# A change to a kernel

A Trainium2 kernel in raw Bass. Each change is traced through the code before it is run; then its result is given, and at the end why.

## The inputs

From the reference program:

~~~python
D_MODEL = 1024
BATCH = 1
SEQ = 256
DEPTH = 2
GRID_W = 64
CTX_LEN = 256
N_MOD = 9
NA_HEADS = 8
HEAD_DIM = 64
NA_WIDTH = NA_HEADS * HEAD_DIM
NA_KH = 8
NA_KW = 16
POOL_GROUPS = 4
POOL_CH = 128
POOL_WIDTH = POOL_GROUPS * POOL_CH
POOL_WINDOWS = (2, 4, 8, 16)
MIX_WIDTH = NA_WIDTH + POOL_WIDTH
IN_WIDTH = 3 * NA_WIDTH + POOL_WIDTH
D_FF = 2816
ROPE_THETA = 10000.0
ROPE_PAIRS = HEAD_DIM // 4
RMS_EPS = 1e-6
NEG_INF = -1e30
DEPTH_2 = 4
CHUNK = 64
N_MIXERS = 3
N_GLA = (DEPTH_2 + 2) // 3
N_MLA = (DEPTH_2 + 1) // 3
N_CONV = DEPTH_2 // 3
ALPHA = (2 * DEPTH_2) ** 0.25
BETA = (8 * DEPTH_2) ** -0.25
LN_EPS = 1e-5
PLE_DIM = 256
D_FF_2 = 4 * D_MODEL
MAX_OFFSET = 4096
GLA_HEADS = 4
GLA_DK = D_MODEL // 2 // GLA_HEADS
GLA_DV = D_MODEL // GLA_HEADS
GLA_GATE_RANK = 16
GLA_TAU = 16.0
GLA_HK = GLA_HEADS * GLA_DK
GLA_HV = GLA_HEADS * GLA_DV
GLA_SPLITS = [GLA_HK, 2 * GLA_HK, 2 * GLA_HK + GLA_HV, 2 * GLA_HK + GLA_HV + D_MODEL]
MLA_HEADS = 8
MLA_NOPE = 128
def setup_inputs(seed=0):
    out = dict(first_inputs(seed))
    for name, value in second_inputs(seed + 1).items():
        if name != "x":
            out[name + "_2"] = value
    return out
def setup_inputs(seed=0):
    import zlib
    import numpy as np
    out = dict(_drawn_inputs(seed))
    spreads = {}
    factors = {'b_mod': 3.867,
     'na_rpb': 8.0,
     'pool_scale': 3.437,
     'gla_b_gate_2': 7.887,
     'gla_norm_g_2': 8.0,
     'mla_q_norm_2': 8.0,
     'mla_kv_norm_2': 8.0}
    for name, (base, spread) in spreads.items():
        noise = np.random.default_rng([zlib.crc32(name.encode()), seed]).standard_normal(out[name].shape)
        drawn = base * np.exp(spread * noise) if base else spread * noise
        out[name] = __import__('jax').numpy.asarray(drawn.astype(out[name].dtype))
    for name, factor in factors.items():
        out[name] = (out[name] * factor).astype(out[name].dtype)
    return out
~~~

## The kernel

This version passes the check below. Parts that the changes do not touch are left out, as marked.

~~~python
from contextlib import ExitStack
import numpy as np
import concourse.bass as bass
from concourse import mybir
F32 = mybir.dt.float32
F32R = mybir.dt.float32r
I32 = mybir.dt.int32
ALU = mybir.AluOpType
ACT = mybir.ActivationFunctionType
AX = mybir.AxisListType
P = 128
D = 1024
DK = D // P
T = 256
TT = 2 * T
# ... lines 16 to 18 left out
D_FF = 2816
FT = D_FF // P
GRID_W = 64
ROWS = T // GRID_W
NA_HEADS, HEAD_DIM, NA_KH, NA_KW = 8, 64, 8, 16
NA_WIDTH = NA_HEADS * HEAD_DIM
POOL_WINDOWS = (2, 4, 8, 16)
ROPE_PAIRS = HEAD_DIM // 4
NEG = -1e30
ALPHA = (2 * DEPTH_2) ** 0.25
CHUNK = 64
GLA_HEADS, GLA_DK, GLA_DV, GLA_RANK, GLA_TAU = 4, 128, 256, 16, 16.0
# ... lines 31 to 34 left out
RAW, CUT = 4, 2
SC = 256
# ... lines 37 to 42 left out
        self.sem, self.n = sem, 0
# ... lines 44 to 49 left out
        self.a_ready = None
        self.x_ready = None
        self.rows = None
        self.lag = (0, 0)
        self.root = None
        self.turned, self.projected, self.project_slot, self.project_banks = 0, 0, 0, ()
# ... lines 56 to 84 left out
class Signals:
    def __init__(self, sems):
# ... lines 87 to 102 left out
        self.scored = Signal(sems["scored"])
# ... lines 104 to 106 left out
        self.inverted = Signal(sems["inverted"])
# ... lines 108 to 113 left out
def constants():
    c = {}
    tok = np.arange(T)
    inv = (10000.0 ** (-np.arange(ROPE_PAIRS) / ROPE_PAIRS)).astype(np.float32)
# ... lines 118 to 128 left out
    eye_row = np.eye(GRID_W, dtype=np.float32)[::-1]
    c["na_flip"] = np.kron(np.eye(P // GRID_W, dtype=np.float32), eye_row)
    col = np.arange(GRID_W)
    start = np.clip(col - NA_KW // 2, 0, GRID_W - NA_KW)
    valid = (col[None] >= start[:, None]) & (col[None] < start[:, None] + NA_KW)
    m = np.where(valid, 0.0, NEG).astype(np.float32)
    c["na_mask"] = np.concatenate([m, m], 0)
    def counts(length):
        t = np.arange(length)
        out = np.zeros((len(POOL_WINDOWS), length), np.float32)
        for g, w in enumerate(POOL_WINDOWS):
            out[g] = np.clip(t - w // 2 + w, 0, length) - np.clip(t - w // 2, 0, length)
        return np.broadcast_to((1.0 / out).astype(np.float32)[None], (P,) + out.shape).copy()
# ... lines 142 to 148 stand in the diff
    q, k = np.arange(T)[:, None] // CHUNK, np.arange(T)[None] // CHUNK
    m = np.where(k <= q, 0.0, NEG).astype(np.float32)
    c["mla_mask"] = m.reshape(2, P, T).transpose(1, 0, 2).copy()
    half = MLA_ROPE // 2
    f = (10000.0 ** (-np.arange(half) * (2.0 / MLA_ROPE))).astype(np.float32)
    sign = np.where((np.arange(P) // half) % 2 == 0, -1.0, 1.0)
    c["mla_freq"] = np.stack([np.tile(f, P // half), sign.astype(np.float32)], 1).astype(np.float32)
    c["eye"] = np.eye(P, dtype=np.float32)
    c["mod_sum"] = np.tile(np.eye(P // 4, 2, dtype=np.float32), (4, 1))
    return c
VECTORS = (
    ("b_mod", DEPTH * N_MOD * DK), ("norm_g", DEPTH * 6 * DK), ("pool_scale", DEPTH * 4),
    ("gla_b_gate_2", 2 * GLA_HEADS), ("gla_norm_g_2", 2 * 2), ("mla_q_norm_2", 2), ("mla_kv_norm_2", 2),
    ("ln_g_2", DEPTH_2 * 2 * DK), ("ln_b_2", DEPTH_2 * 2 * DK), ("conv_w_2", 3 * DK), ("c", DK), ("c_ctx", DK),
)
COL = {}
# ... lines 165 to 167 left out
def build(nc, A, out, upto=99):
    with ExitStack() as ctx:
        def sb(name, shape, dt=F32, scope=ctx):
            return scope.enter_context(nc.sbuf_tensor(name, shape, dt))
# ... lines 172 to 179 left out
        a_hi = sb("a_hi", [P, DK, TT], F32R)
        a_lo = sb("a_lo", [P, DK, TT], F32R)
# ... lines 182 to 184 left out
        tmp_g = sb("tmp_g", [P, 2, TT])
        tmp_y = sb("tmp_y", [P, 2, TT])
        r_tmp = sb("r_tmp", [P, TT])
# ... lines 188 to 192 left out
        eye = sb("eye", [P, P])
        ones = sb("ones", [P, P])
# ... lines 195 to 198 left out
        stat = sb("stat", [P, 24])
        banks = ctx.enter_context(nc.psum_tensor("bank", [P, 8, 512], F32))
        bank = [banks[:, i, :] for i in range(8)]
# ... lines 202 to 218 left out
        with ExitStack() as h:
# ... lines 220 to 222 left out
            bias = sb("bias", [P, 2, NA_HEADS, T], F32, h)
            prob = sb("prob", [P, 2, 2, TT], F32, h)
            probT = sb("probT", [P, 2, 2, TT], F32, h)
        with ExitStack() as h:
            rows_in = sb("rows_in", [P, 4, P], F32, h)
            x_in = sb("x_in", [P, 2, 2, D], F32, h)
            zero_pad = sb("zero_pad", [P, 127], F32, h)
            m_first = sb("m_first", [P, 2 * FIRST_MODS, 4, SC], F32, h)
        with ExitStack() as h:
            qg = sb("qg", [P, GLA_HEADS, T], F32, h)
            kg = sb("kg", [P, GLA_HEADS, T], F32, h)
            v_g = sb("v_g", [P, 2, D], F32, h)
            L = sb("decay_sum", [P, GLA_HEADS, T], F32, h)
            e_l = sb("e_l", [P, GLA_HEADS, T], F32, h)
            e_end = sb("e_end", [P, GLA_HEADS, T], F32, h)
            e_pos = sb("e_pos", [P, GLA_HEADS, T], F32, h)
            e_neg = sb("e_neg", [P, GLA_HEADS, T], F32, h)
            q_low = sb("q_low", [P, GLA_HEADS, T], F32, h)
# ... lines 241 to 247 stand in the diff
            w_gate = sb("w_gate", [GLA_RANK, GLA_HEADS * P], F32, h)
# ... lines 249 to 256 stand in the diff
            qr = sb("qr", [P, 8, T], F32, h)
            qs = sb("qs", [P, 8, T], F32, h)
            kn = sb("kn", [P, 8, T], F32, h)
            v_m = sb("v_m", [P, 2, 8 * MLA_V], F32, h)
            kr = sb("kr", [P, 2, T], F32, h)
            c_in = sb("c_in", [P, 4, T], F32, h)
            cos_m = sb("cos_m", [P, T], F32, h)
            sin_m = sb("sin_m", [P, T], F32, h)
            mask_m = sb("mask_m", [P, 2, T], F32, h)
            prob_m = sb("prob_m", [P, 2, 2, T], F32, h)
# ... lines 267 to 289 left out
        def walk(who, e):
# ... lines 291 to 321 left out
            def load(n, i, step, src, kt=DK, width=SC, view=None):
                if not sp:
                    return
                dst = w_raw[:, n % RAW, 0:kt, 0:width] if view is None else view(w_raw[:, n % RAW, :, :])
# ... lines 326 to 331 left out
                e.dma_start(dst, s).then_inc(landed[n % RAW], 16)
            def cut(m, i=None, step=0, halves=(0, 1)):
                if total and m >= total[0]:
                    return
                for half in halves:
                    c = slice(half * P, half * P + P)
                    raw, hi, lo = w_raw[:, m % RAW, :, c], cut_slot(w_hi, m)[:, :, c], cut_slot(w_lo, m)[:, :, c]
                    if act:
# ... lines 340 to 343 left out
                        e.activation(hi, raw, ACT.Copy).then_inc(S.hi_ready.sem, 1)
                    if dve:
                        e.wait_ge(S.hi_ready.sem, val(2 * m + half + 1, i, 2 * step))
                        e.tensor_tensor(lo, raw, hi.bitcast(F32), ALU.subtract).then_inc(S.lo_ready.sem, 1)
# ... lines 348 to 386 left out
            def mod_rows(i, j, per):
# ... lines 388 to 408 left out
                if dve:
# ... lines 410 to 412 left out
                    e.tensor_copy(at.rows[:, j % 2, :], b).then_inc(S.mod_rows.sem, 1)
            def mod_turn(i, j, per):
# ... lines 415 to 423 left out
                if act:
                    e.wait_ge(S.mod_turned.sem, val(count + 1, i, per))
                    for m in range(2):
                        e.activation(part(mod[:], 2 * (t + m), i, 4 * per, 2), b[:, 2 * m:2 * m + 2], ACT.Identity,
                                     bias=part(cols[:], COL["b_mod"] + t + m, i, 2 * per, 1)).then_inc(S.mod_done.sem, 1)
# ... lines 429 to 448 left out
            def gemm(w, kgs, pairs, per, rhs, evict, by, mod_per=0, first_col=0, sums=None, between=None, after=None):
# ... lines 450 to 462 left out
                def body(i, start):
                    for p in range(start * per, (start + 1) * per):
                        n = at.slot + p * each
                        b = bank[2 * (p % 2):2 * (p % 2) + 2]
                        for g, (k0, kt) in enumerate(kgs):
                            if mod_per:
                                mod_rows(i, p * mod_per + g, per * mod_per)
                            col = first_col + p * SC
# ... lines 471 to 517 left out
            def gate_up(w, t0, pairs, n, mod_per):
# ... lines 519 to 529 left out
                def body(i, p0, per):
                    for p in range(p0, p0 + per):
                        first = ready if p == 0 and i is None else None
                        s = base.slot + p * each - 1
                        for half in range(2):
# ... lines 535 to 537 left out
                            col = half * D_FF + t0 * P + p * SC
                            load(s, i, step, lambda: wm[:, :, col:col + SC] if i is None
                                 else wm[:, :, bass.ds(e.snap(i * (per * SC) + col), SC)])
                            if pe:
                                by, b0 = (S.dve_evicted, base.d) if half else (S.act_evicted, base.a)
# ... lines 543 to 573 left out
            def to_z(n, add=False):
                def evict(i, p, per, used, b, ms):
                    for m in ms:
                        dst = part(z_f, (2 * p + m) * TT, i, 2 * per * TT, n)
# ... lines 578 to 584 left out
            def copy_to(flat, width, n, scale=1.0, func=ACT.Copy):
                def evict(i, p, per, used, b, ms):
                    if act:
                        for m in ms:
                            e.wait_ge(S.slot_used.sem, used(m))
                            e.activation(part(flat, (2 * p + m) * width, i, 2 * per * width, n), b[m][:, 0:n],
                                         func, scale=scale).then_inc(S.act_evicted.sem, 1)
# ... lines 592 to 628 left out
            def group_sums(dst, src, n, start, stop):
                w = n // 4
                for g in range(4):
                    mm = e.matmul(dst[32 * g:32 * g + 32, 0:w], ones[:, 0:32], src[:, g * w:g * w + w], start=start, stop=stop)
                mm.then_inc(S.pe.sem, 1)
            def spread(dst, small, n):
                w = n // 4
                for g in range(4):
                    mm = e.matmul(dst[:, g * w:g * w + w], picks[:, g, :], small[:, 0:w], start=True, stop=True)
                mm.then_inc(S.pe.sem, 1)
# ... lines 639 to 689 left out
            def inverse_root(n, scale, eps, to=7):
                small = r_tmp[:, 0:n // 4]
# ... lines 692 to 706 left out
            def vec(name, row, n=1):
                return cols[:, COL[name] + row:COL[name] + row + n]
# ... lines 709 to 728 left out
            def pre_norm(layer, g_row, chunk, n, summed=False):
# ... lines 730 to 739 left out
                scaled, done = {}, {}
# ... lines 741 to 804 left out
            def attention(pairs, keys, biased, bias, scores, values, p_buf, pt_buf, out_at, finish):
# ... lines 806 to 826 left out
                for t in range(U + 3):
                    if pe:
# ... lines 829 to 839 left out
                        if 0 <= t - 2 < U:
# ... lines 841 to 846 left out
                            for kb, m in order:
                                rows, col = out_at(q, m)
# ... lines 849 to 998 left out
            def rope_na():
                base_p, base_d = S.pe.n, S.dve.n
# ... lines 1001 to 1041 left out
            def pool_products(layer, n):
                base_p, base_a, base_d = S.pe.n, S.act.n, S.dve.n
                for g in range(4):
                    b = bank[6 + g % 2][:, 0:n]
                    scale = vec("pool_scale", layer * 4 + g)
# ... lines 1047 to 1063 left out
            def mix(layer, last):
# ... lines 1065 to 1090 left out
                base_p, base_d = S.pe.n, S.dve.n
# ... lines 1092 to 1136 left out
            def e_border():
                if not pool:
                    border()
# ... lines 1140 to 1142 left out
            def cut_x():
                done = {}
# ... lines 1145 to 1157 left out
            def product_norm(w, kgs, rhs, row):
# ... lines 1159 to 1171 left out
                far, root, quarter = bank[5][:, 0:T], bank[4][:, 0:T], T // 4
                mean_s, mean_2, small = (tmp_y[:, 1, T:T + quarter], tmp_y[:, 1, T + quarter:T + 2 * quarter], r_tmp[:, 0:quarter])
                summed, shifted, squared, powered = {}, {}, {}, {}
# ... lines 1175 to 1273 left out
                for p in range(4):
                    b = bank[2 * (p % 2):2 * (p % 2) + 2]
                    for g, (k0, kt) in enumerate(kgs):
# ... lines 1277 to 1295 left out
                        if p == 1 and g == 0:
                            if act:
                                e.wait_ge(S.pe.sem, S.pe.n)
                                e.activation(centre, centre_sum, ACT.Copy, scale=4.0).then_inc(S.act.sem, 1)
# ... lines 1300 to 1331 left out
                if act:
                    e.wait_ge(S.pe.sem, of_mean)
                    e.activation(mean_s, mean[:, 0:quarter], ACT.Copy).then_inc(S.act.sem, 1)
# ... lines 1335 to 1341 left out
                def centre_tile(k):
                    if dve:
                        e.tensor_tensor(tile(k), tile(k), far, ALU.subtract).then_inc(S.dve.sem, 1)
                    S.dve.n += 1
                    centred[k] = S.dve.n
                if dve:
# ... lines 1348 to 1351 left out
                    e.tensor_tensor(small, power[:, 0:quarter], mean_2, ALU.subtract).then_inc(S.dve.sem, 1)
                S.dve.n += 2
                if act:
                    e.wait_ge(S.dve.sem, S.dve.n)
                    e.activation(small, small, ACT.Sqrt, bias=stat[:, 1:2]).then_inc(S.act.sem, 1)
                S.act.n += 1
                if dve:
                    e.wait_ge(S.act.sem, S.act.n)
                    e.reciprocal(small, small).then_inc(S.dve.sem, 1)
# ... lines 1361 to 1365 left out
                rooted = S.pe.n
                centred, scaled, done = {}, {}, {}
# ... lines 1368 to 1372 left out
                if dve:
                    e.wait_ge(S.pe.sem, rooted)
                for k in range(DK + 1):
                    if k < DK:
# ... lines 1377 to 1381 left out
                        if act:
                            e.wait_ge(S.dve.sem, S.dve.n)
                            e.activation(a_hi[:, k, 0:T], tile(k), ACT.Identity, bias=vec("ln_b_2", row + k)).then_inc(S.act.sem, 1)
                            e.activation(xt[:, k, 0:T], tile(k), ACT.Identity, bias=vec("ln_b_2", row + k)).then_inc(S.act.sem, 1)
                        S.act.n += 2
                        scaled[k] = S.act.n - 1
                    if k:
                        m = k - 1
                        if dve:
                            e.wait_ge(S.act.sem, scaled[m])
                            e.scalar_tensor_tensor(out=a_lo[:, m, 0:T], in0=tile(m), scalar=vec("ln_b_2", row + m),
                                                   in1=a_hi[:, m, 0:T].bitcast(F32), op0=ALU.add, op1=ALU.subtract).then_inc(S.dve.sem, 1)
# ... lines 1394 to 1399 left out
            def mlp(i):
                base = Counts(a=S.act_evicted.n, d=S.dve_evicted.n, h=S.hidden_hi.n, l=S.hidden_lo.n)
                def squared_relu(i, p, per, used, b, ms):
                    if act:
                        for m in ms:
                            e.wait_ge(S.slot_used.sem, used(m))
                            e.wait_ge(S.dve_evicted.sem, val(base.d + 2 * p - 1 + m, i, 2 * per))
                            e.activation(tmp_g[:, m, 0:T], b[m][:, 0:T], ACT.Relu).then_inc(S.act_evicted.sem, 1)
                    if dve:
                        for m in ms:
# ... lines 1410 to 1412 left out
                            e.tensor_tensor(tmp_y[:, m, 0:T], tmp_g[:, m, 0:T], tmp_g[:, m, 0:T], ALU.mult).then_inc(S.dve_evicted.sem, 1)
# ... lines 1414 to 1420 left out
                    e.wait_ge(S.act.sem, S.act.n)
                    e.wait_ge(S.dve.sem, S.dve.n)
                product_norm(A["mlp_w2_2"][i], [(8 * g, 8) for g in range(4)],
                             lambda k: (h_hi_f[:, k * T:k * T + T], h_lo_f[:, k * T:k * T + T]), (i * 2 + 1) * DK)
            def wide_slot(src, kt, width, tiles, go_on=True, later=None):
                n = at.slot
                view = lambda t: t.rearrange("p k c -> p (k c)")[:, 0:kt * width].rearrange("p (k c) -> p k c", c=width)
                load(n, None, 0, lambda: src, view=view)
                if pe:
                    e.wait_ge(S.lo_ready.sem, 2 * n + 2)
# ... lines 1431 to 1440 stand in the diff
            p_in, p_hi, p_lo, pj = xt[:, 0:2, T:TT], a_hi[:, 0:2, T:TT], a_lo[:, 0:2, T:TT], xt[:, :, T:TT]
            def ple_load(i):
                if pool:
                    side_wait()
                    border()
                side_load(p_in, A["p_2"][i, 0].rearrange("(b p) d -> p b d", p=P))
            def ple_turn():
                base_p = S.pe.n
                for k in range(2):
# ... lines 1450 to 1458 left out
                    if act:
                        e.wait_ge(S.pe.sem, base_p + k + 1)
                        e.activation(p_hi[:, k, :], b, ACT.Copy).then_inc(S.act.sem, 1)
                    S.act.n += 1
                    if dve:
                        e.wait_ge(S.act.sem, S.act.n)
                        e.tensor_tensor(p_lo[:, k, :], b, p_hi[:, k, :].bitcast(F32), ALU.subtract).then_inc(S.dve.sem, 1)
# ... lines 1466 to 1468 left out
            def ple_project(i, order, later=None):
                at.project_slot, at.project_banks = at.slot, order
                if pe:
                    e.wait_ge(S.dve.sem, at.turned)
                wide_slot(matrix(A["ple_w_proj_2"][i]), 2, D,
                          [(bank[order[m // 2]][:, (m % 2) * T:(m % 2) * T + T],
                            lambda hi, lo, k, m=m: (hi[:, k, m * P:m * P + P], lo[:, k, m * P:m * P + P], p_hi[:, k, :], p_lo[:, k, :]))
                           for m in range(8)], False, later)
            def ple_keep():
                ahead(at.project_slot, None, 0)
                for j in range(4):
                    if act:
                        e.wait_ge(S.slot_used.sem, 2 * at.project_slot + 2)
                        e.activation(pj[:, 2 * j:2 * j + 2, :], bank[at.project_banks[j]][:, :].rearrange("p (m t) -> p m t", t=T),
                                     ACT.Copy).then_inc(S.act.sem, 1)
                S.act.n += 4
                at.projected = S.act.n
            def ple(i):
# ... lines 1487 to 1489 left out
                def gated(i, p, per, used, b, ms):
                    for m in ms:
                        if act:
                            e.wait_ge(S.slot_used.sem, used(m))
                            e.wait_ge(S.dve_evicted.sem, base.d + 2 * p - 1 + m)
                            e.activation(tmp_g[:, m, 0:T], b[m][:, 0:T], ACT.Sigmoid).then_inc(S.act_evicted.sem, 1)
                        if dve:
                            t = 2 * p + m
                            e.wait_ge(S.act_evicted.sem, base.a + t + 1)
                            e.tensor_tensor(tmp_y[:, m, 0:T], tmp_g[:, m, 0:T], pj[:, t, :], ALU.mult).then_inc(S.dve_evicted.sem, 1)
                            e.wait_ge(S.dve_evicted.sem, base.d + t + 1)
                            e.tensor_tensor(xt[:, t, 0:T], xt[:, t, 0:T], tmp_y[:, m, 0:T], ALU.add).then_inc(S.dve.sem, 1)
# ... lines 1502 to 1509 left out
            def a_from(src, made, used):
                base_a, base_d = S.act.n, S.dve.n
                for k in range(DK):
                    if act:
                        if k == 0:
                            e.wait_ge(S.slot_used.sem, 2 * used)
                        e.wait_ge(S.dve.sem, made(k))
                        e.activation(a_hi[:, k, 0:T], src(k), ACT.Copy).then_inc(S.act.sem, 1)
                    if dve:
                        e.wait_ge(S.act.sem, base_a + k + 1)
                        e.tensor_tensor(a_lo[:, k, 0:T], src(k), a_hi[:, k, 0:T].bitcast(F32), ALU.subtract).then_inc(S.dve.sem, 1)
                at.a_ready = {k: (S.dve, base_d + k + 1) for k in range(DK)}
                S.act.n += DK
                S.dve.n += DK
# ... lines 1524 to 1530 left out
            def gla(j, i):
# ... lines 1532 to 1542 left out
                def decays():
# ... lines 1544 to 1563 left out
                    if act:
                        e.wait_ge(S.pe.sem, S.pe.n)
                        for h in range(GLA_HEADS):
                            e.activation(e_l[:, h, :], bank[4 + h % 2][:, (h // 2) * T:(h // 2) * T + T], ACT.Identity,
                                         bias=vec("gla_b_gate_2", j * GLA_HEADS + h)).then_inc(S.act.sem, 1)
# ... lines 1569 to 1598 left out
                    one("dve", lambda: e.tensor_tensor(flat(e_pos), flat(kg), flat(e_pos), ALU.mult))
                    yield
                    one("dve", lambda: e.tensor_copy(g_end[:, :].unsqueeze(2), ch(e_l)[:, :, CHUNK - 1:CHUNK]))
                    one("dve", lambda: e.tensor_tensor(flat(e_l), flat(qg), flat(e_l), ALU.mult))
                    one("dve", lambda: e.tensor_tensor(flat(e_end), flat(kg), flat(e_end), ALU.mult))
                steps = decays()
                gemm(w, [(0, DK)], 2, 2, a_op(T), copy_to(flat(qg), T, T, GLA_DK ** -0.5), S.act_evicted, between=steps)
                ple_turn()
                gemm(w, [(0, DK)], 2, 2, a_op(T), copy_to(flat(kg), T, T), S.act_evicted, first_col=hk, between=steps)
                token_major(w, 2 * hk, 4, T, lambda t, s: v_g[:, t, s * SC:(s + 1) * SC], between=steps)
                gemm(w, [(0, DK)], 4, 4, a_op(T), copy_to(flat(r_gate), T, T, 1.0, ACT.Silu), S.act_evicted, first_col=2 * hk + D,
                     between=steps)
                for _ in steps:
# ... lines 1612 to 1722 stand in the diff
                return qg[:, t, :] if t < 4 else kg[:, t - 4, :]
            TWO_PI = (6.28125, 0.0019350051879882812, 3.019916050561733e-07)
            def mla_angles():
                if dve or act:
                    side_wait()
                one("dve", lambda: e.tensor_scalar(ang[:, 0, :], pos_i[:, :], freq[:, 0:1], None, ALU.mult))
                for dst, quarter in ((cos_m, 0.25), (sin_m, 0.0)):
                    r = ang[:, 1, :]
                    one("dve", lambda: e.tensor_scalar(r, ang[:, 0, :], 1.0 / (2 * np.pi), quarter, ALU.mult, ALU.add))
                    one("dve", lambda: e.tensor_copy(pos_i[:, :], r))
                    one("dve", lambda: e.scalar_tensor_tensor(out=r, in0=pos_i[:, :], scalar=-TWO_PI[0], in1=ang[:, 0, :], op0=ALU.mult, op1=ALU.add))
                    one("dve", lambda: e.scalar_tensor_tensor(out=r, in0=pos_i[:, :], scalar=-TWO_PI[1], in1=r, op0=ALU.mult, op1=ALU.add))
                    one("dve", lambda: e.scalar_tensor_tensor(out=r, in0=pos_i[:, :], scalar=-TWO_PI[2], in1=r, op0=ALU.mult, op1=ALU.add))
# ... lines 1736 to 1741 left out
            def mla(j, i):
# ... lines 1743 to 1760 left out
                if act:
                    e.wait_ge(S.slot_used.sem, 2 * at.slot)
                    e.activation(kr[64:128, 0, :], bank[4][64:128, 0:T], ACT.Copy).then_inc(S.act.sem, 1)
                    e.activation(kr[64:96, 1, :], bank[4][96:128, 0:T], ACT.Copy).then_inc(S.act.sem, 1)
                    e.activation(kr[96:128, 1, :], bank[4][64:96, 0:T], ACT.Copy).then_inc(S.act.sem, 1)
                S.act.n += 3
                e_border()
                for c, name in enumerate(("mla_q_norm_2", "mla_kv_norm_2")):
# ... lines 1769 to 1776 left out
                    for t in range(2):
# ... lines 1778 to 1782 left out
                        if act:
                            e.wait_ge(S.dve.sem, S.dve.n)
                            e.activation(a_hi[:, k, 0:T], c_in[:, k, :], ACT.Copy).then_inc(S.act.sem, 1)
                        S.act.n += 1
                        if dve:
                            e.wait_ge(S.act.sem, S.act.n)
                            e.tensor_tensor(a_lo[:, k, 0:T], c_in[:, k, :], a_hi[:, k, 0:T].bitcast(F32), ALU.subtract).then_inc(S.dve.sem, 1)
# ... lines 1790 to 1793 left out
                low = slice(64, 128)
# ... lines 1795 to 1803 left out
                for half in range(2):
                    tiles, b0 = [], 4 * half
# ... lines 1806 to 1811 left out
                    for h in range(4):
                        hh, b = half * 4 + h, bank[b0 + h]
                        if act:
                            e.wait_ge(S.slot_used.sem, 2 * at.slot)
                            e.activation(qn[:, hh, :], b[:, 0:T], ACT.Copy, scale=MLA_SCALE).then_inc(S.act.sem, 1)
                            e.activation(qr[64:128, hh, :], b[64:128, T:TT], ACT.Copy, scale=MLA_SCALE).then_inc(S.act.sem, 1)
                        if dve:
                            e.wait_ge(S.act.sem, S.act.n + 2)
                            e.tensor_scalar(qs[64:96, hh, :], b[96:128, T:TT], MLA_SCALE, None, ALU.mult).then_inc(S.dve.sem, 1)
                            e.tensor_scalar(qs[96:128, hh, :], b[64:96, T:TT], MLA_SCALE, None, ALU.mult).then_inc(S.dve.sem, 1)
# ... lines 1822 to 1827 left out
                for half in range(2):
                    b0 = 4 * half
# ... lines 1830 to 1839 left out
                    for x in range(2):
                        if act:
                            e.wait_ge(S.slot_used.sem, 2 * at.slot)
                            e.activation(kn[:, half * 4 + 2 * x:half * 4 + 2 * x + 2, :],
                                         bank[b0 + x][:, :].rearrange("p (m t) -> p m t", t=T), ACT.Copy).then_inc(S.act.sem, 1)
                    S.act.n += 2
                    for t in range(2):
                        if dve:
                            e.wait_ge(S.slot_used.sem, 2 * at.slot)
                            e.tensor_copy(v_m[:, t, half * 512:half * 512 + 512], bank[b0 + 2 + t][:, :]).then_inc(S.dve.sem, 1)
# ... lines 1850 to 1865 left out
            def conv(j, i):
# ... lines 1867 to 1883 left out
                base, out_of = S.dve.n, S.dve_evicted.n
                def taps():
                    for k in range(DK):
                        for tap in range(3):
                            x, f = cu[:, k, tap:tap + T], vec("conv_w_2", tap * DK + k)
                            if dve and tap == 0:
                                e.wait_ge(S.dve_evicted.sem, out_of + k + 1)
                                e.tensor_scalar(cc[:, k, :], x, f, None, ALU.mult).then_inc(S.dve.sem, 1)
                            elif dve:
                                e.wait_ge(S.dve.sem, base + 4 * k + tap)
                                e.scalar_tensor_tensor(out=cc[:, k, :], in0=x, scalar=f, in1=cc[:, k, :], op0=ALU.mult,
                                                       op1=ALU.add).then_inc(S.dve.sem, 1)
# ... lines 1896 to 1906 left out
            def finish():
                border()
                base_p, base_d = S.pe.n, S.dve.n
# ... lines 1910 to 1997 left out
~~~

## The check

Each version is built for the chip and then run in the instruction-level simulator with its race detector on. The run must end, and the outputs must be finite and agree with the reference within bounds. A version can fail by a data race, a semaphore race, a deadlock, NaN or inf, wrong values, a read of memory that it has not written, or a refusal by the build. The simulator fills memory that was never written with NaN and refuses most reads of bytes that still belong to an earlier tile. The race detector takes semaphore waits and drains, with what follows from them, as order. Queue order serves between TensorE's matmuls and transposes, except in the row-tile case below; on another engine it does not order a compute instruction's write after an earlier compute instruction's read, whatever the distance. It also counts as data races, when nothing orders them, two engines on one PSUM bank and 32-partition quadrant, reads included; two matmuls from different row tiles of one tiling mode into one bank and quadrant; and two Pool instructions in which different Q7 cores both read or both write the same 16 partitions, the cores being counted from each operand's start partition. A wait on an engine's compute instruction covers its earlier compute instructions. Most reads of SBUF or PSUM bytes last written under another tensor's name are refused, padding included.

## Change 1, to the kernel above

~~~diff
--- before.py
+++ after.py
@@ -142,7 +142,7 @@
     c["pool_row"], c["pool_ctx"] = counts(GRID_W), counts(T)
     s, t = np.arange(CHUNK)[:, None], np.arange(CHUNK)[None]
     low = (t >= s).astype(np.float32)
-    c["gla_low"], c["gla_up"] = np.concatenate([low, low]), np.concatenate([1 - low, 1 - low])
+    c["gla_low"], c["gla_up"] = (np.kron(np.eye(2, dtype=np.float32), m) for m in (low, 1 - low))
     first = np.ones((P, GLA_HEADS * T), np.float32)
     first[:, ::CHUNK] = 0.0
     c["gla_carry"] = first
@@ -241,7 +241,6 @@
             k_low = sb("k_low", [P, GLA_HEADS, T], F32, h)
             k_tok = sb("k_tok", [P, 2, GLA_HEADS, P], F32, h)
             state = sb("state", [P, GLA_HEADS, GLA_DV], F32, h)
-            sc_g = sb("sc_g", [P, 2, GLA_HEADS, CHUNK], F32, h)
             w_glr = sb("w_glr", [P, DK, GLA_RANK], F32, h)
             g_end = sb("g_end", [P, GLA_HEADS * 4], F32, h)
             g_rank = sb("g_rank", [GLA_RANK, T], F32, h)
@@ -249,8 +248,8 @@
         with ExitStack() as h:
             sb("region_h_2", [P, 16 * 1024], F32, h)
             r_gate = sb("r_gate", [P, DK, T], F32, h)
-            g_low = sb("g_low", [P, CHUNK], F32, h)
-            g_up = sb("g_up", [P, CHUNK], F32, h)
+            g_low = sb("g_low", [P, P], F32, h)
+            g_up = sb("g_up", [P, P], F32, h)
             g_carry = sb("g_carry", [P, GLA_HEADS * T], F32, h)
         with ExitStack() as h:
             qn = sb("qn", [P, 8, T], F32, h)
@@ -1431,10 +1430,12 @@
                     hi, lo = view(cut_slot(w_hi, n)), view(cut_slot(w_lo, n))
                     for j, (dst, ops) in enumerate(tiles):
                         if later and j == later[0]:
-                            e.wait_ge(later[1].sem, later[2])
+                            later[1]()
                         for k in range(kt):
                             mm = three(dst, *ops(hi, lo, k), k == 0, k == kt - 1)
                     mm.then_inc(S.slot_used.sem, 2)
+                elif later:
+                    later[1]()
                 if go_on:
                     ahead(n, None, 0)
                 at.slot += 1
@@ -1612,111 +1613,166 @@
                     pass
                 e_border()
                 fetch_table(ACT.Sqrt)
+                half_rows = lambda c: slice((c % 2) * CHUNK, (c % 2 + 1) * CHUNK)
+                head_part = lambda b0, h: bank[b0 + h // 2][:, (h % 2) * T:(h % 2) * T + T]
+                states = {1: state, 2: q_low, 3: k_low}
+                scores = L[:, :, :].rearrange("p h t -> p (h t)").rearrange("p (b h t) -> p b h t", b=2, h=GLA_HEADS)
+                four = lambda b: b.rearrange("p (h t) -> p h t", t=P)
+                mask = lambda m: m[:, :].unsqueeze(1).to_broadcast([P, GLA_HEADS, P])
                 if pe:
-                    for c in range(4):
-                        rows, tok = slice((c % 2) * CHUNK, (c % 2 + 1) * CHUNK), slice(c * CHUNK, (c + 1) * CHUNK)
-                        for h in range(GLA_HEADS):
-                            col = (c // 2 * GLA_HEADS + h) * CHUNK
-                            e.matmul(bank[6][rows, col:col + CHUNK], k_low[:, h, tok], q_low[:, h, tok], start=True, stop=True)
-                            mm = e.matmul(bank[7][rows, col:col + CHUNK], e_pos[:, h, tok], e_neg[:, h, tok], start=True, stop=True)
-                    mm.then_inc(S.pe.sem, 1)
                     for b in range(2):
                         for h in range(GLA_HEADS):
-                            mm = e.transpose(bank[4 + b][:, h * P:h * P + P], e_end[:, h, b * P:b * P + P], eye[:, :])
+                            mm = e.transpose(bank[2 + b][:, h * P:h * P + P], e_end[:, h, b * P:b * P + P], eye[:, :])
                     mm.then_inc(S.pe.sem, 1)
-                S.pe.n += 2
+                S.pe.n += 1
+                keys_turned = S.pe.n
+                if act:
+                    e.wait_ge(S.pe.sem, keys_turned)
+                    for b in range(2):
+                        e.activation(k_tok[:, b, :, :].rearrange("p h d -> p (h d)"), bank[2 + b][:, :], ACT.Copy).then_inc(S.act.sem, 1)
+                S.act.n += 2
+                keys_kept = S.act.n
+                scored = []
+                for b in range(2):
+                    tok = slice(b * P, b * P + P)
+                    if pe:
+                        for h in range(GLA_HEADS):
+                            e.matmul(bank[4 + b][:, h * P:h * P + P], k_low[:, h, tok], q_low[:, h, tok], start=True, stop=True)
+                            mm = e.matmul(bank[6 + b][:, h * P:h * P + P], e_pos[:, h, tok], e_neg[:, h, tok], start=True, stop=True)
+                        mm.then_inc(S.pe.sem, 1)
+                    S.pe.n += 1
+                    scored.append(S.pe.n)
+                masked = []
+                for b in range(2):
+                    other = four(tmp_g[:, b, :])
+                    if dve:
+                        e.wait_ge(S.pe.sem, scored[b])
+                        e.tensor_tensor(scores[:, b, :, :], four(bank[4 + b]), mask(g_low), ALU.mult).then_inc(S.dve.sem, 1)
+                        e.tensor_tensor(other, four(bank[6 + b]), mask(g_up), ALU.mult).then_inc(S.dve.sem, 1)
+                        e.wait_ge(S.dve.sem, S.dve.n + 2)
+                        e.tensor_tensor(scores[:, b, :, :], scores[:, b, :, :], other, ALU.add).then_inc(S.dve.sem, 1)
+                    S.dve.n += 3
+                    masked.append(S.dve.n)
+                def outer(c, dst):
+                    if pe:
+                        for h in range(GLA_HEADS):
+                            mm = e.matmul(dst(h), k_tok[half_rows(c), c // 2, h, :], v_g[half_rows(c), c // 2, h * GLA_DV:(h + 1) * GLA_DV],
+                                          start=True, stop=True)
+                        mm.then_inc(S.pe.sem, 1)
+                    S.pe.n += 1
+                    return S.pe.n
+                if pe:
+                    e.wait_ge(S.act.sem, keys_kept)
+                outer_0 = outer(0, lambda h: head_part(0, h))
+                outer_1 = outer(1, lambda h: head_part(2, h))
+                if act:
+                    e.wait_ge(S.pe.sem, outer_0)
+                    for x in range(2):
+                        e.activation(state[:, 2 * x:2 * x + 2, :].rearrange("p h t -> p (h t)"), bank[x][:, :], ACT.Copy).then_inc(S.act.sem, 1)
+                S.act.n += 2
+                state_1 = S.act.n
+                if pe:
+                    e.wait_ge(S.dve.sem, masked[0])
+                part_2 = lambda h: bank[4 + 2 * (h // 2)][:, (h % 2) * T:(h % 2) * T + T]
+                outer_2 = outer(2, part_2)
+                made = {}
+                for c, done, part_of in ((1, outer_1, lambda h: head_part(2, h)), (2, outer_2, part_2)):
+                    if dve:
+                        e.wait_ge(S.pe.sem, done)
+                        if c == 1:
+                            e.wait_ge(S.act.sem, state_1)
+                        else:
+                            e.wait_ge(S.dve.sem, made[2])
+                        for h in range(GLA_HEADS):
+                            e.scalar_tensor_tensor(out=states[c + 1][:, h, :], in0=states[c][:, h, :], scalar=g_end[:, h * 4 + c:h * 4 + c + 1],
+                                                   in1=part_of(h), op0=ALU.mult, op1=ALU.add).then_inc(S.dve.sem, 1)
+                    S.dve.n += GLA_HEADS
+                    made[c + 1] = S.dve.n
+                out_of = {}
+                for b in range(2):
+                    for h in range(GLA_HEADS):
+                        if pe:
+                            if b == 0 and h == 0:
+                                e.wait_ge(S.act.sem, state_1)
+                            if b == 0 and h == 2:
+                                e.wait_ge(S.dve.sem, made[2])
+                            if b == 1 and h == 0:
+                                e.wait_ge(S.dve.sem, made[3])
+                            for et in range(2):
+                                col = et * T + b * P
+                                e.matmul(bank[h][:, col:col + P], v_g[:, b, h * GLA_DV + et * P:h * GLA_DV + et * P + P],
+                                         scores[:, b, h, :], start=True, stop=False)
+                                for c in ((1,), (2, 3))[b]:
+                                    mm = e.matmul(bank[h][:, et * T + c * CHUNK:et * T + (c + 1) * CHUNK], states[c][:, h, et * P:et * P + P],
+                                                  e_l[:, h, c * CHUNK:(c + 1) * CHUNK], start=False, stop=c != 2)
+                            if b:
+                                mm.then_inc(S.pe.sem, 1)
+                        if b:
+                            S.pe.n += 1
+                            out_of[h] = S.pe.n
+                quarter = T // 4
+                squared, summed = {}, {}
+                for h in range(GLA_HEADS):
+                    if act:
+                        e.wait_ge(S.pe.sem, summed[h - 2] if h >= 2 else out_of[h])
+                        e.wait_ge(S.pe.sem, out_of[h])
+                        e.activation(tmp_g[:, h % 2, :], bank[h][:, :], ACT.Square).then_inc(S.act.sem, 1)
+                    S.act.n += 1
+                    squared[h] = S.act.n
+                    if pe:
+                        e.wait_ge(S.act.sem, squared[h])
+                        for et in range(2):
+                            group_sums(bank[6][:, h * quarter:h * quarter + quarter], tmp_g[:, h % 2, et * T:et * T + T], T, et == 0, et == 1)
+                    S.pe.n += 2
+                    summed[h] = S.pe.n
+                    for et in range(2):
+                        t = 2 * h + et
+                        if dve:
+                            e.wait_ge(S.act.sem, squared[h])
+                            e.scalar_tensor_tensor(out=qg_kg(t), in0=bank[h][:, et * T:et * T + T], scalar=vec("gla_norm_g_2", j * 2 + et),
+                                                   in1=r_gate[:, t, :], op0=ALU.mult, op1=ALU.mult).then_inc(S.dve.sem, 1)
+                    S.dve.n += 2
+                small = r_tmp[:, 0:GLA_HEADS * quarter]
                 if act:
                     e.wait_ge(S.pe.sem, S.pe.n)
-                    for b in range(2):
-                        e.activation(k_tok[:, b, :, :].rearrange("p h d -> p (h d)"), bank[4 + b][:, :], ACT.Copy).then_inc(S.act.sem, 1)
-                S.act.n += 2
-                sc_f = sc_g[:, :, :, :].rearrange("p a h t -> p (a h) t")
-                bk = lambda b: b[:, :].rearrange("p (a t) -> p a t", t=CHUNK)
-                mask = lambda m: m[:, :].unsqueeze(1).to_broadcast([P, 8, CHUNK])
-                tg = tmp_g[:, 0, :].rearrange("p (a t) -> p a t", t=CHUNK)
+                    e.activation(small, bank[6][:, 0:GLA_HEADS * quarter], ACT.Sqrt, bias=stat[:, 0:1], scale=D / GLA_DV).then_inc(S.act.sem, 1)
+                S.act.n += 1
                 if dve:
-                    e.wait_ge(S.pe.sem, S.pe.n - 1)
-                    e.tensor_tensor(sc_f, bk(bank[6]), mask(g_low), ALU.mult).then_inc(S.dve.sem, 1)
-                    e.tensor_tensor(tg, bk(bank[7]), mask(g_up), ALU.mult).then_inc(S.dve.sem, 1)
-                    e.wait_ge(S.dve.sem, S.dve.n + 2)
-                    e.tensor_tensor(sc_f, sc_f, tg, ALU.add).then_inc(S.dve.sem, 1)
-                S.dve.n += 3
-                for c in range(4):
-                    rows, tok = slice((c % 2) * CHUNK, (c % 2 + 1) * CHUNK), slice(c * CHUNK, (c + 1) * CHUNK)
-                    if pe:
-                        e.wait_ge(S.dve.sem, S.dve.n)
-                        e.wait_ge(S.act.sem, S.act.n)
-                        for h in range(GLA_HEADS):
-                            for et in range(2):
-                                dst = bank[h][:, et * T + c * CHUNK:et * T + (c + 1) * CHUNK]
-                                e.matmul(dst, v_g[rows, c // 2, h * GLA_DV + et * P:h * GLA_DV + et * P + P], sc_g[rows, c // 2, h, :],
-                                         start=True, stop=c == 0)
-                                if c:
-                                    e.matmul(dst, state[:, h, et * P:et * P + P], e_l[:, h, tok], start=False, stop=True)
-                            if c < 3:
-                                mm = e.matmul(bank[4 + h // 2][:, (h % 2) * T:(h % 2) * T + T], k_tok[rows, c // 2, h, :],
-                                              v_g[rows, c // 2, h * GLA_DV:(h + 1) * GLA_DV], start=True, stop=True)
-                        if c == 3:
-                            mm = e.matmul(bank[6][0:1, 0:1], eye[:, 0:1], eye[:, 0:1], start=True, stop=True)
-                        mm.then_inc(S.pe.sem, 1)
-                    S.pe.n += 1
-                    if c < 3:
-                        for h in range(GLA_HEADS):
-                            u = bank[4 + h // 2][:, (h % 2) * T:(h % 2) * T + T]
-                            if dve:
-                                e.wait_ge(S.pe.sem, S.pe.n)
-                                if c == 0:
-                                    e.tensor_copy(state[:, h, :], u).then_inc(S.dve.sem, 1)
-                                else:
-                                    e.scalar_tensor_tensor(out=state[:, h, :], in0=state[:, h, :], scalar=g_end[:, h * 4 + c:h * 4 + c + 1],
-                                                           in1=u, op0=ALU.mult, op1=ALU.add).then_inc(S.dve.sem, 1)
-                        S.dve.n += GLA_HEADS
-                e_border()
-                base_p, base_a = S.pe.n, S.act.n
-                for h in range(GLA_HEADS):
-                    if act:
-                        if h >= 2:
-                            e.wait_ge(S.pe.sem, base_p + h - 1)
-                        e.activation(tmp_g[:, h % 2, :], bank[h][:, :], ACT.Square).then_inc(S.act.sem, 1)
-                    if pe:
-                        e.wait_ge(S.act.sem, base_a + h + 1)
-                        for et in range(2):
-                            mm = e.matmul(bank[6 + h // 2][:, (h % 2) * T:(h % 2) * T + T], ones[:, :], tmp_g[:, h % 2, et * T:et * T + T],
-                                          start=et == 0, stop=et == 1)
-                        mm.then_inc(S.pe.sem, 1)
-                S.pe.n += GLA_HEADS
-                S.act.n += GLA_HEADS
-                if act:
-                    e.wait_ge(S.pe.sem, S.pe.n)
-                    for b in range(2):
-                        e.activation(flat(e_neg)[:, b * TT:b * TT + TT], bank[6 + b][:, :], ACT.Sqrt, bias=stat[:, 0:1],
-                                     scale=D / GLA_DV).then_inc(S.act.sem, 1)
-                S.act.n += 2
-                rooted = S.act.n
-                ple_project(i, (4, 5, 6, 7), (4, S.act, rooted))
-                gated = {}
-                for b in range(2):
-                    if dve:
-                        e.wait_ge(S.act.sem, rooted - 1 + b)
-                        inv = flat(e_neg)[:, b * TT:b * TT + TT]
-                        e.reciprocal(inv, inv).then_inc(S.dve.sem, 1)
-                        e.wait_ge(S.dve.sem, S.dve.n + 1)
-                    S.dve.n += 1
-                    base_d = S.dve.n
-                    for x in range(5):
-                        if dve and x < 4:
-                            t = 4 * b + x
-                            h, et = divmod(t, 2)
-                            e.scalar_tensor_tensor(out=qg_kg(t), in0=bank[h][:, et * T:et * T + T], scalar=vec("gla_norm_g_2", j * 2 + et),
-                                                   in1=e_neg[:, h, :], op0=ALU.mult, op1=ALU.mult).then_inc(S.dve.sem, 1)
-                        if dve and x:
-                            t = 4 * b + x - 1
-                            e.wait_ge(S.dve.sem, base_d + max(2 * x - 2, 1))
-                            e.tensor_tensor(qg_kg(t), qg_kg(t), r_gate[:, t, :], ALU.mult).then_inc(S.dve.sem, 1)
-                        if x:
-                            gated[4 * b + x - 1] = base_d + min(2 * x + 1, 8)
-                    S.dve.n += 8
-                a_from(qg_kg, lambda k: gated[k], at.project_slot)
+                    e.wait_ge(S.act.sem, S.act.n)
+                    e.reciprocal(small, small).then_inc(S.dve.sem, 1)
+                S.dve.n += 1
+                inverted, spread_to = S.dve.n, []
+                def spread_roots():
+                    for h in range(GLA_HEADS):
+                        if pe:
+                            if h == 0:
+                                e.wait_ge(S.dve.sem, inverted)
+                            spread(head_part(2, h), small[:, h * quarter:h * quarter + quarter], T)
+                        S.pe.n += 1
+                        spread_to.append(S.pe.n)
+                ple_project(i, (4, 5, 7, 6), (4, spread_roots))
+                base_a = S.act.n
+                scaled, done = {}, {}
+                for t in range(DK + 2):
+                    if t < DK:
+                        if dve:
+                            if t % 4 == 0:
+                                e.wait_ge(S.pe.sem, spread_to[t // 2 + 1])
+                            e.tensor_tensor(qg_kg(t), qg_kg(t), head_part(2, t // 2)[:, 0:T], ALU.mult).then_inc(S.dve.sem, 1)
+                        S.dve.n += 1
+                        if act:
+                            e.wait_ge(S.dve.sem, S.dve.n)
+                            e.activation(a_hi[:, t, 0:T], qg_kg(t), ACT.Copy).then_inc(S.act.sem, 1)
+                        S.act.n += 1
+                        scaled[t] = S.act.n
+                    if t >= 2:
+                        m = t - 2
+                        if dve:
+                            e.wait_ge(S.act.sem, scaled[m])
+                            e.tensor_tensor(a_lo[:, m, 0:T], qg_kg(m), a_hi[:, m, 0:T].bitcast(F32), ALU.subtract).then_inc(S.dve.sem, 1)
+                        S.dve.n += 1
+                        done[m] = (S.dve, S.dve.n)
+                at.a_ready = done
                 ple_keep()
                 out_product(A["gla_w_out_2"][j], i)
             def qg_kg(t):
~~~

### Trace

1. The diff, hunk by hunk.
- `constants`: `gla_low` and `gla_up` become [128,128] block-diagonal masks built with `kron`.
- `sc_g` is removed; `g_low` and `g_up` grow from [P,64] to [P,128].
- `wide_slot`: `later` becomes (index, callable). It is called at tile `later[0]` on PE, and once on every other engine.
- `gla`:
  - transposes go to banks 2,3, and scores to banks 4..7, masked into `L`;
  - the states are `state`, `q_low`, `k_low`;
  - the outer products go to banks 0,1 / 2,3 / 4,6, and the outputs to `bank[h]`;
  - `group_sums` goes to bank 6 and `spread` to banks 2,3;
  - `ple_project` uses the order (4,5,7,6);
  - a new `a_hi`/`a_lo` loop replaces `a_from`.

2. Space and names. The masks grow by 2×256 B and `sc_g` frees 2 KiB. `scores` is written under `L` before PE reads it, 1024 floats viewed as 2×4×128. `q_low` and `k_low` are [P,4,256], the same shape as `state`. The DMA of the masks is left out.

3. Counter values. Let p, a, d be `S.pe.n`, `S.act.n`, `S.dve.n` at `e_border()`.
- PE: `keys_turned`=p+1, `scored`=[p+2,p+3], `outer_0`=p+4, `outer_1`=p+5, `outer_2`=p+6, `out_of`=p+7..p+10, `summed`=p+12,14,16,18. `group_sums` increments once per call and is called twice, which matches `S.pe.n += 2`.
- ACT: `keys_kept`=a+2, `state_1`=a+4, `squared`=a+5..a+8, Sqrt a+9.
- DVE: `masked`=[d+3,d+6], `made[2]`=d+10, `made[3]`=d+14, gating up to d+22, `inverted`=d+23.

Each wait names a count made earlier in the text, so no cycle forms here. `spread_roots` runs once per engine walk, so `spread_to`=p+19..p+22 agrees on all of them.

4. PSUM reuse in the first half.
- `outer_1` overwrites banks 2,3 after ACT's `k_tok` copies: closed by `e.wait_ge(S.act.sem, keys_kept)`.
- `outer_2` writes banks 4 and 6, which DVE read for b=0: `masked[0]` closes it. DVE's b=1 reads are on banks 5 and 7, which are disjoint.
- Output matmuls into banks 0,1 wait `state_1`; into banks 2,3 they wait `made[2]` at h==2.

5. Do different row tiles meet in one bank? `outer(c)` contracts 64 rows: c=0 and c=2 use rows 0..63, c=1 uses rows 64..127. Their banks are 0,1 / 2,3 / 4,6, so no bank is shared. The later matmuls into those banks contract 128 rows, and they stand behind waits that follow the outer products.

6. SBUF overwrites.
- DVE writes `q_low` (c=1) after `S.pe.sem >= outer_1`=p+5, which covers the score matmuls that read it at p+2 and p+3. `k_low` follows p+6.
- PE reads `scores[:,0]` after `masked[0]`, and `scores[:,1]` after `made[3]`=d+14 > d+6.
- ACT's Square writes `tmp_g[:,0]`, earlier read by DVE as `other`. It waits `out_of[0]`, which follows PE's wait on `made[3]`, so the order is transitive.
- For h≥2, `summed[h-2]` guards the slot against `group_sums`.

7. Accumulation in `bank[h]`. The Trainium skill, page "PSUM — Partial Sum Buffer", states that a start matmul clears the written-bits of the whole bank on its quadrants but leaves the data.
- b=0, et=0: start writes columns 0..127, then c=1 adds at 64..127.
- b=0, et=1: start clears the bits, writes 256..383, then c=1 adds at 320..383.
- b=1, et=0: start writes 128..255, then c=2 adds at 128..191 and c=3 at 192..255.

Every add lands inside the group opened just before it, so no group is broken. In bank 6, head h opens and closes its 64 columns before head h+1 starts.

8. Values.
- The block-diagonal mask zeroes the cross-chunk scores, so contracting 128 keys equals the old 64-row product.
- The states are S1=u0, S2=S1·g[c=1]+u1, S3=S2·g[c=2]+u2, as in the removed recurrence.
- `group_sums` takes `ones[:, 0:32]` from the same `ones`, so `scale=D / GLA_DV` still fits.
- The gate and the root are multiplied in swapped order, which commutes.

9. Second-half banks.
- DVE's gating read of `bank[h]` waits `squared[h]`, so it is ordered against ACT's read of the same bank.
- Bank 6 was read by DVE for c=2 before `made[3]`, which PE awaited.
- `spread` writes banks 2,3 after `inverted`=d+23, which covers the gating reads up to d+22 and, through a+9, the Squares.
- In `ple_project`, tiles 0..3 go to banks 4,5, whose last DVE reads end by d+14. Tiles 4,5 go to bank 7 and tiles 6,7 to bank 6, both after `later[1]()` at j=4, so ACT's Sqrt read of bank 6 is over.
- In the final loop, t=0 waits `spread_to[1]` (heads 0,1, all of bank 2) and t=4 waits `spread_to[3]` (bank 3). DVE reads bank 2 while PE writes bank 3, then 7 and 6, so none collide.

10. Same-engine neighbours on DVE.
- The scale at t reads `qg_kg(t)`, written by the gating at or before d+22. The wait on `spread_to` follows PE's wait on d+23, so this is ordered.
- The `a_lo` read waits `scaled[m]`, which follows ACT's wait on the scale.
- The reciprocal waits a+9.

11. The removed waits. `a_from` carried `e.wait_ge(S.slot_used.sem, 2 * used)` with `used=at.project_slot`. Does the new loop need it?
- It writes `a_hi[:, t, 0:T]` and `a_lo[:, m, 0:T]` while project tiles 4..7 still run.
- Those tiles read `p_hi = a_hi[:, 0:2, T:TT]` and `p_lo`, that is columns 256..511. The writes cover columns 0..255, so the bytes are disjoint.
- The earlier gemm reads of columns 0..255 precede p+20 in PE's queue. DVE awaits p+20 at t=0, and ACT awaits DVE before its first `a_hi` write. A wait on PE covers its earlier instructions, which closes this.

The removed mid-section `e_border()` is replaced by the waits in steps 6 and 9.

12. `ple_keep` waits `2 * at.project_slot + 2` before reading banks 4,5,7,6 through `at.project_banks`, the same order as the writes. `out_product` reuses banks 0..3 in lines left out. `at.a_ready[k]` follows the scale at t=k+2, so k=0 does not yet cover the bank 2 read at t=3 or the bank 3 reads at t=7. A full K=8 product needs k=7, but its first matmul targets `bank[0:2]` for p=0, whose last readers ended by d+22. Banks 2,3 come at p=1, after `a_ready[7]`, which is the last DVE instruction of the loop.

13. Legality. Each DVE instruction has one PSUM tensor input. `group_sums` writes at partitions 32g, and every matmul output stays inside one bank.

14. Weighing. No printed line leaves an unordered access, a broken accumulation group or a wrong count. The riskiest new access is ACT's write of `a_hi[:, t, 0:T]` without the old `slot_used` wait. It is closed by disjoint columns and by `e.wait_ge(S.pe.sem, spread_to[t // 2 + 1])`. The residual risk is a race in the left-out `out_product`. The version is expected to pass.

Verdict before the run: it passes the check (chance of passing: 77 in 100).

### Result

The version passed the check. It also gave the right result on a Trainium2 chip.

## Why change 1 passed

A near version failed with a data race:

~~~text
PsumBankConflict: PSUM bank conflict (core 0): DVE READ(bank) and the earlier PE WRITE(bank) both use PSUM bank 2, partitions 0-31, and nothing orders them: the earlier instruction is PE instruction #9936 and engine DVE is only synchronized with PE instructions through #9932.
Prior Instruction I-10352 :  PE Matmult out=[dt.float32@bank_set+1472:[[4096, 128], [1, 64]]] in=[dt.float32@r_tmp_set+64:[[512, 128], [1, 64]], dt.float32@picks_set+384:[[512, 128], [1, 128]]] start_tensor_calc=True stop_tensor_calc=True tile_size=(128, 128) tile_position=(0, 0)  update:S[pe]++1
[cut]
~~~

From that version to this one:

~~~diff
--- before.py
+++ after.py
@@ -1757,6 +1757,6 @@
                     if t < DK:
                         if dve:
-                            if t % 2 == 0:
-                                e.wait_ge(S.pe.sem, spread_to[t // 2])
+                            if t % 4 == 0:
+                                e.wait_ge(S.pe.sem, spread_to[t // 2 + 1])
                             e.tensor_tensor(qg_kg(t), qg_kg(t), head_part(2, t // 2)[:, 0:T], ALU.mult).then_inc(S.dve.sem, 1)
                         S.dve.n += 1
~~~

The tightest place is the final loop, where DVE reads `head_part(2, t // 2)` just after `spread_roots`. `head_part` packs two heads into one bank: heads 0 and 1 fill bank 2 (columns 0..255 and 256..511), heads 2 and 3 fill bank 3. The Trainium skill, page "PSUM — Partial Sum Buffer", states that two engines on one bank and quadrant collide even at disjoint columns, and the check counts this as a race. A read of head 0 must therefore wait for head 1's spread too. `if t % 4 == 0: e.wait_ge(S.pe.sem, spread_to[t // 2 + 1])` does so: t=0 waits `spread_to[1]`, t=4 waits `spread_to[3]`.

The near version waited `spread_to[t // 2]`, so t=0 waited for head 0 only. In its message, I-10352 writes `bank_set+1472`, which is 2×512+448: bank 2, columns 448..511. It reads `r_tmp_set+64` (head 1's quarter) and `picks_set+384` (g=3), so it is the last matmul of head 1's `spread`. DVE was synchronized through #9932, four matmuls before #9936, the end of head 0's `spread`. The DVE read is not printed; it is likely the scale at t=0. Message and page agree. The near version on a chip: not run.

The trace in hindsight. Step 9 decided it: t=0 waits `spread_to[1]` for all of bank 2, t=4 waits `spread_to[3]`. The counts of step 3 recount correctly.

Step 13 is false in "Each DVE instruction has one PSUM tensor input": the add of `scores` and `other`, the reciprocal and the `a_lo` subtract have none; the true bound is at most one.

Step 14 quoted the right wait but ranked the `a_hi` write riskiest; the near version shows the bank 2 read as the place that broke.

Step 12 took the banks of the left-out `out_product` by inference, and step 8 rested on the unprinted contents of `ones` and `picks`. The pass settles both, and the mask loads of step 2.

To carry over. Where two matmul results share one PSUM bank in disjoint columns of the same partitions, check that another engine's first read of that bank waits for the last matmul into the bank, not only for the one that wrote its columns, or that the later matmul waits for that read.
